# A change to a kernel

A Trainium2 kernel in raw Bass. Each change is traced through the code before it is run; then its result is given, and at the end why.

## The inputs

From the reference program:

~~~python
D_MODEL = 2048
BATCH = 1
SEQ = 256
DEPTH = 2
CHUNK = 64
N_A = DEPTH // 2
N_B = DEPTH - N_A
CONV_WIDTH = 31
SB_HEADS = 16
SB_HEAD_DIM = D_MODEL // SB_HEADS
Q_BLOCK = 128
PEER_HEADS = 8
N_KEYS = 128
N_EXPERTS = N_KEYS * N_KEYS
PEER_TOPK = 16
D_QUERY = 256
D_QHALF = D_QUERY // 2
TOKEN_BLOCK = 128
ALPHA = (2.0 * DEPTH) ** 0.25
DEEPNORM_BETA = (8.0 * DEPTH) ** -0.25
LN_EPS = 1e-5
kernel_name = "yoco_conformer_stickbreaking_peer"
_drawn_inputs = setup_inputs
def setup_inputs(seed: int = 0) -> dict:
    key = jax.random.key(seed)
    ks = jax.random.split(key, 20)
    D = D_MODEL
    f32 = jnp.float32
    nrm = lambda k, shape, scale: jax.random.normal(k, shape, f32) * scale
    return {
        "x": jax.random.normal(ks[0], (BATCH, SEQ, D), f32),
        "conv_w_in": nrm(ks[1], (N_A, D, 2 * D), D ** -0.5),
        "conv_b_in": nrm(ks[2], (N_A, 2 * D), 0.02),
        "conv_w_dw": nrm(ks[3], (N_A, CONV_WIDTH, 1, D), CONV_WIDTH ** -0.5),
        "conv_b_dw": nrm(ks[4], (N_A, D), 0.02),
        "conv_ln_g": 1.0 + nrm(ks[5], (N_A, D), 0.02),
        "conv_ln_b": nrm(ks[6], (N_A, D), 0.02),
        "conv_w_out": nrm(ks[7], (N_A, D, D), D ** -0.5 * DEEPNORM_BETA),
        "conv_b_out": nrm(ks[8], (N_A, D), 0.02),
        "attn_w_kv": jnp.concatenate([
            nrm(ks[9], (D, D), D ** -0.5),
            nrm(ks[10], (D, D), D ** -0.5 * DEEPNORM_BETA)], axis=1),
        "attn_w_q": nrm(ks[11], (N_B, D, D), D ** -0.5),
        "attn_w_o": nrm(ks[12], (N_B, D, D), D ** -0.5 * DEEPNORM_BETA),
        "peer_w_q": nrm(ks[13], (DEPTH, D, PEER_HEADS * D_QUERY), D ** -0.5),
        "peer_sub_keys": nrm(ks[14], (DEPTH, PEER_HEADS, 2, N_KEYS, D_QHALF), D_QHALF ** -0.5),
        "peer_u": nrm(ks[15], (DEPTH, N_EXPERTS, D), D ** -0.5),
        "peer_v": nrm(ks[16], (DEPTH, N_EXPERTS, D), DEEPNORM_BETA),
        "ln_g": 1.0 + nrm(ks[17], (DEPTH, 2, D), 0.02),
        "ln_b": nrm(ks[18], (DEPTH, 2, D), 0.02),
    }
def setup_inputs(seed=0):
    import zlib
    import numpy as np
    out = dict(_drawn_inputs(seed))
    spreads = {}
    factors = {}
    for name, (base, spread) in spreads.items():
        noise = np.random.default_rng([zlib.crc32(name.encode()), seed]).standard_normal(out[name].shape)
        drawn = base * np.exp(spread * noise) if base else spread * noise
        out[name] = __import__('jax').numpy.asarray(drawn.astype(out[name].dtype))
    for name, factor in factors.items():
        out[name] = (out[name] * factor).astype(out[name].dtype)
    return out
~~~

## The kernel

This version passes the check below. Parts that the changes do not touch are left out, as marked.

~~~python
from contextlib import ExitStack
import concourse.bass as bass
from concourse import mybir
F32 = mybir.dt.float32
F32R = mybir.dt.float32r
U32 = mybir.dt.uint32
ALU = mybir.AluOpType
ACT = mybir.ActivationFunctionType
AX_X = mybir.AxisListType.X
P = 128
LN_EPS = 1e-5
TOPK = 16
RING = 4
U_RING = 8
TURNED = (1, 5)
G_RING = 6
D_RING = 4
BATCH = 4
# ... lines 19 to 24 stand in the diff
LN_HEAD = 9
HEAD_STEPS = 31
PART_LOGITS = 1
# ... lines 28 to 36 left out
def build(nc, x, conv_w_in, conv_b_in, conv_w_dw, conv_b_dw, conv_ln_g, conv_ln_b, conv_w_out, conv_b_out,
          attn_w_kv, attn_w_q, attn_w_o, peer_w_q, peer_sub_keys, peer_u, peer_v, ln_g, ln_b, out):
    _, S, D = x.shape
    KC = D // P
    TB = S // P
# ... lines 42 to 44 left out
    LAYERS, PH, _, NKEY, DQ = peer_sub_keys.shape
    HC = PH * 2
    NEXP = peer_u.shape[1]
    SLOTS = PH * TOPK
    GROUPS = SLOTS // U_RING
    DOTTED = [s for s in range(U_RING) if s not in TURNED]
    NT, ND = len(TURNED), len(DOTTED)
    HALF = D // 2
# ... lines 53 to 58 stand in the diff
        return HEAD_STEPS * h + (PART_STEPS if h >= EARLY_HEADS else 0)
    def part_at(tb, half):
        n = 2 * tb + half
        return HEAD_STEPS * (PH if n else EARLY_HEADS) + PART_STEPS * n
    Q = D // 512
    PANELS = 8
    assert TB == 2 and KC == 16 and Q == 4 and NKEY == P and DQ == P and HC == KC
    P_OUT, P_WQ = 2 * PANELS, [3 * PANELS, 8 * PANELS]
    P_K, P_V, P_Q, P_O = 4 * PANELS, 5 * PANELS, 6 * PANELS, 7 * PANELS
# ... lines 68 to 72 left out
    U_K, U_V, U_Q, U_O = first_half(P_K), first_half(P_V), first_half(P_Q), first_half(P_O)
    TOKEN_MAJOR = (range(U_OUT, U_OUT + HALVES), range(U_V, U_V + HALVES), range(U_O, U_O + HALVES))
    with ExitStack() as ctx:
        def sb(name, shape, dt=F32):
            return ctx.enter_context(nc.sbuf_tensor(name, shape, dt))
        def sem(name):
            return ctx.enter_context(nc.semaphore(name))
        ps = ctx.enter_context(nc.psum_tensor("ps", [P, 8, 512], F32))
# ... lines 81 to 88 left out
        work = sb("work", [P, 20480])
# ... lines 90 to 99 left out
        stats = sb("stats", [P, TB, Q, 6])
        mv = sb("mv", [P, TB, 2])
        lnv = sb("lnv", [P, TB, 3])
        index = sb("index", [P, TB, SLOTS], U32)
        index_v = sb("index_v", [P, TB, SLOTS], U32)
# ... lines 105 to 107 left out
        coef = sb("coef", [P, TB, SLOTS])
# ... lines 109 to 172 left out
        hot = view(16384, SLOTS, TOPK)
# ... lines 174 to 185 left out
        u_row = [sem(f"u_row{i}") for i in range(U_RING)]
        g_row = [sem(f"g_row{i}") for i in range(G_RING)]
        v_all = [sem(f"v_all{i}") for i in range(D_RING)]
# ... lines 189 to 195 left out
        w_rounded, w_split = sem("w_rounded"), sem("w_split")
# ... lines 197 to 207 left out
        ln_steps = [sem(f"ln_steps{i}") for i in range(4)]
# ... lines 209 to 214 left out
        index_copied, pool_tick = sem("index_copied"), sem("pool_tick")
        u_used = sem("u_used")
        dot_x_turned, dot_x_taken = sem("dot_x_turned"), sem("dot_x_taken")
# ... lines 218 to 223 stand in the diff
        set_made, set_weighed, set_weighed_pool = sem("set_made"), sem("set_weighed"), sem("set_weighed_pool")
        set_used = sem("set_used")
        numbers_ready, numbers_taken = sem("numbers_ready"), sem("numbers_taken")
# ... lines 227 to 234 left out
        v_tab = peer_v.rearrange("l e (c d) -> (l e c) d", c=2)
        def panel_chan(slot):
            return ring[:, slot, :].rearrange("p (c n) -> p c n", c=KC)
        def panel_tok(slot):
            return ring[:, slot, :].rearrange("p (c n) -> p c n", c=2)
# ... lines 240 to 243 left out
        def raw_half(u):
            slot, m = (u // 2) % 2, u % 2
            if any(u in r for r in TOKEN_MAJOR):
                return panel_tok(slot)[:, m, :]
            return panel_chan(slot)[:, :, m * P:(m + 1) * P]
# ... lines 249 to 255 left out
        def turned_banks(h):
            return ps[:, Q + 2 * h:Q + 2 * h + 2, :].rearrange("p a (b c) -> p (a b) c", c=P)
        def add_tile(k):
# ... lines 259 to 264 stand in the diff
            return (Q + 2) * tb
        def mix_bank(tb, b):
            return 2 * tb + b
        def add_sum(tb):
            return ps[:, Q * tb:Q * tb + Q // 2, :].rearrange("p a b -> p (a b)")
# ... lines 270 to 278 left out
        def _(sp):
            for tb in range(TB):
                sp.dma_start(x_tok[:, tb, :], x[0, tb * P:(tb + 1) * P, :]).then_inc(x_loaded, 16)
            def by_columns(w):
                return w.rearrange("(c p) n -> p c n", p=P)
            def load_chan(w, n, col):
                sp.dma_start(panel_chan(n % RING), by_columns(w)[:, :, col:col + 256]).then_inc(panel[n % RING], 16)
            def load_rows(n):
                if n and n % 2 == 0:
                    sp.wait_ge(ln_steps[n - 1], TB * LN_STEPS)
                for i, w in enumerate((ln_g, ln_b)):
                    sp.dma_start(ln_rows[:, i, :], w[n // 2, n % 2:n % 2 + 1, :].partition_broadcast(P)) \
                      .then_inc(rows_loaded, 16)
            def load_keys(layer):
                sp.dma_start(sk_raw, peer_sub_keys[layer].rearrange("h c k d -> k (h c) d")).then_inc(sk_loaded, 16)
            sp.dma_start(vec_raw[0:NB_IN, :], conv_b_in.rearrange("l (r p) -> (l r) p", p=P)).then_inc(vec_loaded, 16)
            for i, w in enumerate((conv_b_dw, conv_ln_g, conv_ln_b)):
                at = NB_IN + i * KC
                sp.dma_start(vec_raw[at:at + KC, :], w.rearrange("l (r p) -> (l r) p", p=P)).then_inc(vec_loaded, 16)
            taps_by_row = conv_w_dw.rearrange("l w o (c p) -> (l w o c) p", p=P)
            RT = W * KC // 4
            sp.dma_start(taps_raw[0:RT, :, :], taps_by_row.rearrange("(r q) p -> q r p", q=RT)).then_inc(vec_loaded, 16)
# ... lines 301 to 303 left out
            sp.dma_start(bias_row[0:1, :], conv_b_out).then_inc(bias_loaded, 16)
            load_keys(0)
            with sp.Fori(1, 2 * PANELS // RING) as i:
                for s in range(RING):
                    sp.wait_ge(proj, 2 * RING * i + (2 * s - 2 * RING + (2 if s % 2 else 3)))
                    sp.dma_start(panel_chan(s), by_columns(w_in)[:, :, bass.ds(i * 512 + ((s % 2) * D + (s // 2) * 256), 256)]) \
                      .then_inc(panel[s], 16)
            def load_split(w, n, p, token_major=False, col=0):
                local = n - P_OUT
                if local < 2:
                    sp.wait_ge(proj, IN_HALVES - 5 + local)
                elif n >= P_K + 2 or n < P_K:
                    sp.wait_ge(w_split, 2 * (local - 1))
# ... lines 317 to 320 left out
                sp.dma_start(to, src).then_inc(panel[local % 2], 16)
            for p in range(PANELS):
                load_split(conv_w_out[0], P_OUT + p, p, True)
                if p == 1:
                    sp.wait_ge(pe_conv, 1)
                    load_rows(0)
            for p in range(PANELS):
                load_split(peer_w_q[0], P_WQ[0] + p, p)
            def load_v(layer):
                rows = peer_v[layer]
                full = NKEY // D_RING - 1
                sp.wait_ge(ln_steps[2 * layer], TB * LN_STEPS)
                with sp.Fori(0, full) as i:
                    for k in range(D_RING):
                        sp.wait_ge(d_used, i * D_RING + (layer * NKEY + k + 1))
                        sp.dma_start(all_v[:, k, :], rows[bass.ds(i * (D_RING * P) + k * P, P), HALF:D]).then_inc(v_all[k], 16)
                sp.wait_ge(mix_taken, 2 + BATCHES * TB * (layer + 1))
                for k in range(D_RING):
                    row = full * D_RING + k
                    if k == 2:
                        sp.wait_ge(d_used, D_RING + layer * NKEY + full * D_RING)
                        load_rows(2 * layer + 1)
                    if k >= 2:
                        sp.wait_ge(d_used, D_RING + layer * NKEY + row - 1)
                    sp.dma_start(last_v[:, k % 2, :], rows[row * P:(row + 1) * P, HALF:D]).then_inc(v_last[k % 2], 16)
            load_v(0)
            sp.wait_ge(d_used, D_RING + NKEY)
# ... lines 348 to 354 left out
            for p in range(PANELS):
                load_split(attn_w_o[0], P_O + p, p, True)
                if p == 2:
                    sp.wait_ge(o_split, HEADS)
                    load_keys(1)
            for p in range(PANELS):
                load_split(peer_w_q[1], P_WQ[1] + p, p)
            load_v(1)
            for tb in range(TB):
                for half in range(2):
                    sp.wait_ge(ln_steps[3], LN_STEPS * tb + LN_HEAD + 2 * half + 2)
                    cols = slice(half * (D // 2), (half + 1) * (D // 2))
                    sp.dma_start(out[0, tb * P:(tb + 1) * P, cols], x_tok[:, tb, cols]).then_inc(stored, 16)
            sp.wait_ge(stored, 16 * TB * 2)
        @block.gpsimd
        def _(pool):
            pool.memset(ones[:, :], 1.0).then_inc(consts, 1)
# ... lines 372 to 385 left out
            pool.sem_inc(pool_free, 1)
# ... lines 387 to 389 left out
            def convolve(first, last):
                with pool.Fori(first, last) as i:
                    pool.wait_ge(glu_done, i * 4 + 5)
                    pool.sem_inc(pool_tick, 1)
                    pool.wait_ge(pool_fed, i * 2 + 2)
                    pool.sem_inc(pool_tick, 1)
                    pool.wait_ge(pool_steps, i * STEPS + STEPS)
                    pool.sem_inc(pool_tick, 1)
                    pool.tensor_scalar(pool_sum, pool_pad[:, 0:S], pool_tap[:, 0:1], pool_tap[:, W:W + 1],
                                       ALU.mult, ALU.add).then_inc(pool_steps, 1)
                    product(1).then_inc(pool_steps, 1)
                    for w in range(1, W):
# ... lines 402 to 404 left out
                        pool.tensor_tensor(out=pool_sum, in0=pool_sum, in1=pool_prod[:, w % 3, :], op=ALU.add).then_inc(pool_steps, 1)
                    pool.wait_ge(pool_steps, i * STEPS + 2 * STEPS)
                    pool.sem_inc(pool_tick, 1)
                    chunk = conv[:, bass.ds(i * 4, 1), :].rearrange("p a b -> p (a b)")
# ... lines 409 to 415 left out
            def split_half(u):
                pool.wait_ge(w_rounded, u + 1)
                pool.wait_ge(proj, buffer_free(u))
                whole = u in TOKEN_MAJOR[0]
                for q in range(Q):
                    part = slice(q * 512, (q + 1) * 512) if whole else (slice(None), slice(q * Q, (q + 1) * Q))
                    last = pool.tensor_tensor(out=half_as(w_lo, u)[:, part] if whole else half_as(w_lo, u)[:, part[1], :],
                                              in0=raw_half(u)[:, part] if whole else raw_half(u)[:, part[1], :],
                                              in1=(half_as(w_hi, u)[:, part] if whole else half_as(w_hi, u)[:, part[1], :]).bitcast(F32),
                                              op=ALU.subtract)
                last.then_inc(w_split, 1)
            for u in range(2):
                split_half(U_OUT + u)
            for layer in range(LAYERS):
                pool.wait_ge(w_split, U_WQ[layer])
                def copy_numbers(half, tb, slots, copies):
                    pool.tensor_copy(index_now[:, half, :], index[:, tb, slots]).then_inc(index_copied, 1)
                    pool.wait_ge(index_copied, copies)
                    pool.sem_inc(pool_tick, 1)
                def gather_tile(half, s, turns, uses):
                    if s in TURNED:
                        pool.wait_ge(u_turned, turns + (2 * TURNED.index(s) + 2))
                    else:
                        pool.wait_ge(u_used, uses + (DOTTED.index(s) + 1))
                    pool.sem_inc(pool_tick, 1)
                    pool.indirect_dma_start(
                        u_tile(s), None, u_tab,
# ... lines 443 to 449 stand in the diff
                    else:
                        copy_numbers(half, tb, bass.ds(i * (2 * U_RING) + first, U_RING), i * 2 + copies)
                    for s in range(U_RING):
                        gather_tile(half, s, n * (2 * NT) if i is None else i * (4 * NT) + n * (2 * NT),
                                    n * ND if i is None else i * (2 * ND) + n * ND)
                opening = layer * TB * GROUPS
                for u in range(HALVES):
                    split_half(U_WQ[layer] + u)
# ... lines 458 to 464 stand in the diff
                for s in range(2, RING):
                    gather_tile(0, s, opening * 2 * NT, opening * ND)
                pool.wait_ge(proj, 2 * (P_WQ[layer] + PANELS))
                for s in range(RING, U_RING):
                    gather_tile(0, s, opening * 2 * NT, opening * ND)
                gather_group(0, 1, 1)
                with pool.Fori(0, GROUPS // 4 - 1) as i:
                    for half in range(2):
                        gather_group(0, 2 + half, half, i)
                for tb, part in ((0, 1), (1, 0), (1, 1)):
                    pool.wait_ge(route[layer], part_at(tb, part) + PART_INDEX)
                    with pool.Fori(0, GROUPS // 4) as i:
                        for half in range(2):
# ... lines 478 to 484 stand in the diff
                        add_tile(n % G_RING), None, v_tab,
                        bass.IndirectOffsetOnAxis(ap=index_v[:, n % TB, n // TB:n // TB + 1], axis=0)).then_inc(g_row[n % G_RING], 16)
                for n in range(G_RING):
                    if n == 2:
                        pool.wait_ge(h_steps, 2 + 2 * NT * GROUPS * TB * (layer + 1))
                    gather_add(n)
                pool.wait_ge(slot_taken, layer * TB + 2)
                for r in range(ROUNDS):
# ... lines 493 to 498 left out
                    if r < FIRST_ADDS:
                        gather_add(G_RING + r)
                for n in range(G_RING + FIRST_ADDS, OPEN_GATHERS):
                    gather_add(n)
                def gather_adds(half, first_slot, count, copies, n):
                    pool.tensor_copy(index_add[:, half, :, 0:count], index_v[:, :, first_slot]).then_inc(index_copied, 1)
                    pool.wait_ge(index_copied, copies)
                    pool.sem_inc(pool_tick, 1)
                    for k in range(TB * count):
                        pool.wait_ge(g_used, n + k)
                        pool.sem_inc(pool_tick, 1)
# ... lines 510 to 521 stand in the diff
            pe.sem_inc(u_turned, 2 * NT)
            pe.sem_inc(h_steps, 2)
            pe.sem_inc(set_used, SETS)
            def turn_x(n):
                for tb in range(TB):
                    if n == 0 and tb == 0:
                        pe.wait_ge(x_loaded, 16 * TB)
                    for j in range(KC // 4):
                        if n:
                            pe.wait_ge(ln_steps[n - 1], LN_STEPS * tb + LN_HEAD + j + 1)
                        for c in range(4):
                            mm = pe.transpose(ps[:, Q * tb + j, c * P:(c + 1) * P],
                                              x_tok[:, tb, (4 * j + c) * P:(4 * j + c + 1) * P], ident[:, :])
                        mm.then_inc(xt_ready, 1)
            def passes(k, u, hi, lo, cols, x_cols):
                for w, xx in ((w_hi, hi), (w_hi, lo), (w_lo, hi)):
                    yield half_as(w, u)[:, k, cols] if cols is not None else half_as(w, u), xx[:, k, x_cols]
            def multiply_chan(u, j):
                for k in range(KC):
                    for t, (w, xx) in enumerate(passes(k, u, x_hi, x_lo, slice(0, P), slice(0, S))):
                        mm = pe.matmul(ps[:, j, 0:S], w, xx, start=(k == 0 and t == 0), stop=(k == KC - 1 and t == 2))
                mm.then_inc(proj, 1)
            def split_chan(u0, taken0):
                with pe.Fori(0, HALVES // 8) as i:
                    for j in range(8):
                        pe.wait_ge(w_split, i * 8 + (u0 + j + 1))
                        pe.wait_ge(chunk_taken, i * 8 + (taken0 + j + 1))
                        multiply_chan(u0 + j, j)
            def split_tok(u0, hi, lo, ready, add):
                def multiply(k, tb):
                    for q in range(Q):
                        if k == KC - 1 and q:
                            mm.then_inc(bank_sum, 1)
                        for t, (w, xx) in enumerate(passes(k, u0 + k, hi, lo, None, slice(tb * P, (tb + 1) * P))):
                            mm = pe.matmul(ps[:, Q * tb + q, :], xx, w[:, q * 512:(q + 1) * 512],
                                           start=(not add and k == 0 and t == 0), stop=(k == KC - 1 and t == 2),
                                           skip_group_check=True)
                    return mm
                for k in range(KC):
                    pe.wait_ge(w_split, u0 + k + 1)
# ... lines 562 to 568 left out
            def residual(tb, q):
                return pe.matmul(ps[:, Q * tb + q, :], alpha_ident[:, :], x_tok[:, tb, q * 512:(q + 1) * 512],
# ... lines 571 to 614 left out
            for n, k in enumerate(CONV_ORDER):
                if n == EARLY_SUMS:
                    pe.wait_ge(glu_done, 4 + KC)
                    pe.wait_ge(bias_loaded, 16)
                    for b in range(6):
                        if b >= Q:
                            wait_shifted(pe, PE_CHUNKS[b - Q])
# ... lines 622 to 634 left out
            def peer(layer):
# ... lines 636 to 644 left out
                with pe.Fori(0, PANELS // RING) as i:
                    for s in range(RING):
                        for m in range(2):
                            j = 2 * s + m
                            pe.wait_ge(w_split, i * 8 + (U_WQ[layer] + j + 1))
# ... lines 650 to 666 left out
                def turn_coef(tb):
                    pe.wait_ge(numbers_taken, (layer + 1) * TB)
                    pe.wait_ge(coef_done, layer * TB + tb + 1)
                    pe.transpose(ps[:, coef_bank(tb), 0:P], coef[:, tb, :], ident[:, :]).then_inc(slot_ready, 1)
# ... lines 671 to 746 left out
                for i in range(full):
                    for k in range(D_RING):
                        pe.wait_ge(v_all[k], (layer * full + i + 1) * 16)
                        weigh(i * D_RING + k, all_v[:, k, :]).then_inc(d_used, 1)
                for k in range(D_RING):
                    pe.wait_ge(v_last[k % 2], (2 * layer + k // 2 + 1) * 16)
                    mm = weigh(full * D_RING + k, last_v[:, k % 2, :]).then_inc(d_used, 1)
# ... lines 754 to 760 left out
            for t in range(-2, HEADS + 3):
                if t + 2 < HEADS:
                    h = t + 2
                    pe.wait_ge(w_split, U_Q + h + 1)
# ... lines 765 to 798 left out
            for b in range(6):
                if b == 4:
                    pe.wait_ge(o_split, HEADS)
                residual(b // Q, b % Q)
# ... lines 803 to 805 left out
        def _(act):
            act.sem_inc(chunk_taken, 8)
            act.sem_inc(mix_taken, 2)
            act.sem_inc(u_taken, 2)
            act.sem_inc(score_taken, 8)
            def take_x(n):
                for b in range(8):
                    tb, j = b // Q, b % Q
                    act.wait_ge(xt_ready, 8 * n + b + 1)
                    to = x_hi if n else x_chan
                    act.activation(to[:, 4 * j:4 * j + 4, tb * P:(tb + 1) * P],
                                   ps[:, b, :].rearrange("p (a b) -> p a b", a=4), ACT.Copy).then_inc(xt_taken, 1)
            def norm(n, tb):
                if tb == 0 or n % 2:
                    act.preload_act_table(ACT.Sqrt)
                v = lnv[:, tb, :]
                act.wait_ge(ln_steps[n], LN_STEPS * tb + 6)
                act.activation(v[:, 1:2], v[:, 0:1], ACT.Sqrt).then_inc(ln_act[n], 1)
            def round_half(u):
                if u % 2 == 0:
                    n = P_OUT + u // 2
                    act.wait_ge(panel[n % 2], 16 * landed(n))
                act.wait_ge(proj, buffer_free(u))
                act.activation(half_as(w_hi, u), raw_half(u), ACT.Copy).then_inc(w_rounded, 1)
            def exp_of(layer, tb, half):
                act.wait_ge(route[layer], part_at(tb, half) + PART_LOGITS)
                part = logits[:, half * (PH // 2):(half + 1) * (PH // 2), :]
# ... lines 833 to 846 left out
            with act.Fori(0, KC // 4) as i:
                for b in range(4):
                    act.wait_ge(proj, i * 8 + (2 * b + 2))
                    act.sem_inc(act_tick, 1)
                    act.wait_ge(glu_done, i * 4 + (b + 3))
                    act.sem_inc(act_tick, 1)
                    act.activation(sig[:, b % 2, :], ps[:, b, S:2 * S], ACT.Sigmoid,
                                   bias=vec[:, bass.ds(i * 4 + (KC + b), 1)]).then_inc(sig_ready, 1)
# ... lines 855 to 859 left out
            for k in CONV_ORDER[KC // 2:]:
                if k == CONV_ORDER[-1]:
                    act.wait_ge(pe_conv, 2)
                    for u in range(2):
                        round_half(U_OUT + u)
# ... lines 865 to 882 left out
            def peer(layer):
# ... lines 884 to 911 left out
                def gelu_of(tb):
                    n = layer * TB + tb
                    act.wait_ge(u_used, ND * (1 + (n + 1) * GROUPS))
                    act.wait_ge(h_taken, NT * (1 + (n + 1) * GROUPS))
                    act.activation(coef[:, tb, :], coef[:, tb, :], ACT.Gelu).then_inc(gelu_done, 1)
# ... lines 917 to 936 left out
                def take_turned(tb, i):
                    for e in range(NT):
                        n = (layer * TB + tb) * GROUPS * NT + e
                        for h in range(2):
                            act.wait_ge(u_turned, i * (2 * NT) + (2 * NT + 2 * n + h + 1))
                            act.sem_inc(act_tick, 1)
                            act.wait_ge(h_steps, i * (2 * NT) + (2 * n + h + 1))
                            act.sem_inc(act_tick, 1)
# ... lines 945 to 955 left out
                with act.Fori(12, GROUPS) as i:
# ... lines 957 to 973 left out
                with act.Fori(0, DOUBLE) as i:
# ... lines 975 to 977 left out
                with act.Fori(2 * DOUBLE, GROUPS) as i:
# ... lines 979 to 983 left out
                def weigh_set(i, m):
                    act.wait_ge(set_made, i * SETS + (layer * ROUNDS * SETS + m + 1))
                    for k in range(PAIR):
                        last = act.activation(hot_set[:, m, 0, k, :], hot_set[:, m, 0, k, :], ACT.Copy,
                                              scale=by_slot[:, 1, 2, bass.ds(i * (SETS * PAIR) + (m * PAIR + k), 1)])
# ... lines 989 to 995 left out
                with act.Fori(0, 1) as i:
                    weigh_round(i, True)
                with act.Fori(1, ROUNDS) as i:
# ... lines 999 to 1009 stand in the diff
                c = u - 2
                if c < U_V:
                    act.wait_ge(proj, IN_HALVES + c + 1)
                    act.activation(k_t[:, c - U_K, :], ps[:, c % 8, 0:S], ACT.Copy).then_inc(chunk_taken, 1)
                elif c == U_Q - 1:
                    act.wait_ge(first_sum, 2)
                    for b in range(8):
                        if b == Q:
                            act.wait_ge(proj, 2 * P_Q)
                        act.activation(v_tok[:, b // Q, (b % Q) * 512:(b % Q + 1) * 512], ps[:, b, :], ACT.Copy).then_inc(v_taken, 1)
            act.preload_act_table_set("natural_log_exp_and_others")
            for t in range(-1, HEADS + 3):
                if t + 3 < HEADS + 2:
                    round_half(U_Q + t + 3)
                if t + 1 < HEADS:
                    h = t + 1
                    act.wait_ge(proj, IN_HALVES + U_Q + h + 1)
# ... lines 1027 to 1047 left out
            for u in range(2, HALVES):
                round_half(U_O + u)
            peer(1)
        @block.vector
        def _(dve):
            dve.sem_inc(u_used, ND)
            dve.sem_inc(h_taken, NT)
            dve.sem_inc(g_used, G_RING)
            dve.sem_inc(glu_done, 4)
# ... lines 1057 to 1063 left out
            def gated(i, b, to):
                dve.wait_ge(sig_ready, i * 4 + (b + 1))
                dve.scalar_tensor_tensor(out=to, in0=ps[:, b, 0:S], scalar=column(i * 4 + b),
                                         in1=sig[:, b % 2, :], op0=ALU.add, op1=ALU.mult).then_inc(glu_done, 1)
# ... lines 1068 to 1073 left out
            def chunk_steps(i, b, at, pad, e, shift):
# ... lines 1075 to 1078 left out
                dve.tensor_scalar(acc_c[:, e, :], pad[:, 0:S], tap_c[:, e, 0:1],
                                  column(i * 4 + (NB_IN + b)), ALU.mult, ALU.add).then_inc(conv_steps, 1)
                chunk = conv[:, bass.ds(i * 4 + b, 1), :].rearrange("p a b -> p (a b)")
                for w in range(1, W):
                    dve.wait_ge(conv_steps, at + (1 + w))
                    dve.scalar_tensor_tensor(out=acc_c[:, e, :] if w < W - 1 else chunk, in0=pad[:, w:w + S], scalar=tap_c[:, e, w:w + 1],
                                             in1=acc_c[:, e, :], op0=ALU.mult, op1=ALU.add).then_inc(conv_steps, 1)
# ... lines 1086 to 1096 left out
            def convolve_last():
# ... lines 1098 to 1110 left out
                for n, k in enumerate(PE_CHUNKS):
                    dve.wait_ge(pe_conv, n + 1)
                    dve.scalar_tensor_tensor(out=conv[:, k, :], in0=ps[:, Q + n, 0:S], scalar=vec[:, NB_IN + k:NB_IN + k + 1], in1=pilot,
                                             op0=ALU.add, op1=ALU.subtract).then_inc(shifted, 1)
# ... lines 1115 to 1132 left out
            dve.scalar_tensor_tensor(out=ch_rstd[:, 0, :], in0=ps[:, 6, 0:S], scalar=LN_EPS, in1=ch_msq,
                                     op0=ALU.add, op1=ALU.subtract).then_inc(ch_steps, 1)
# ... lines 1135 to 1151 left out
            def split_half(u):
                dve.wait_ge(w_rounded, u + 1)
                dve.wait_ge(proj, buffer_free(u))
                dve.tensor_tensor(out=half_as(w_lo, u), in0=raw_half(u), in1=half_as(w_hi, u).bitcast(F32),
                                  op=ALU.subtract).then_inc(w_split, 1)
# ... lines 1157 to 1164 left out
            dve.wait_ge(w_split, U_OUT + 2)
            for u in range(2, HALVES):
                split_half(U_OUT + u)
                if u + 2 < KC:
                    conv_low(u + 2)
# ... lines 1170 to 1177 stand in the diff
                dve.tensor_scalar(lnv[:, tb, 0:1], mv[:, tb, 1:2], LN_EPS, None, ALU.add).then_inc(ln_steps[n], 1)
                dve.wait_ge(rows_loaded, 32 * (n + 1))
                for c in range(2):
                    cols = slice(c * HALF, (c + 1) * HALF)
                    of = ps[:, Q * tb + 2 * c:Q * tb + 2 * c + 2, :].rearrange("p a b -> p (a b)")
                    dve.scalar_tensor_tensor(out=of, in0=of, scalar=mv[:, tb, 0:1], in1=ln_rows[:, 0, cols],
                                             op0=ALU.subtract, op1=ALU.mult).then_inc(ln_steps[n], 1)
                dve.wait_ge(ln_act[n], tb + 1)
                dve.reciprocal(lnv[:, tb, 2:3], lnv[:, tb, 1:2]).then_inc(ln_steps[n], 1)
                dve.wait_ge(ln_steps[n], at + LN_HEAD)
                for q in range(Q):
                    cols = slice(q * 512, (q + 1) * 512)
                    dve.scalar_tensor_tensor(out=x_tok[:, tb, cols], in0=ps[:, Q * tb + q, :], scalar=lnv[:, tb, 2:3],
                                             in1=ln_rows[:, 1, cols], op0=ALU.mult, op1=ALU.add).then_inc(ln_steps[n], 1)
# ... lines 1192 to 1207 left out
            def route_keys(layer, h):
                dve.wait_ge(score_taken, 8 + HC * layer + 2 * h + 2)
                top16(lambda r: key_s[:, r // 2, 2 * h + r % 2, :], lambda r: key_i[:, r // 2, 2 * h + r % 2, :],
                      lambda r: score[:, r // 2, (2 * h + r % 2) * NKEY:(2 * h + r % 2 + 1) * NKEY], 2 * TB, head_at(h), route[layer])
            def route_pairs(layer, h):
                done = route[layer]
                at = head_at(h) + 20
                dve.tensor_tensor(out=pair_s[:, :, :].rearrange("p t (a b) -> p t a b", a=TOPK),
                                  in0=key_s[:, :, 2 * h, :].unsqueeze(3).to_broadcast([P, TB, TOPK, TOPK]),
                                  in1=key_s[:, :, 2 * h + 1, :].unsqueeze(2).to_broadcast([P, TB, TOPK, TOPK]),
                                  op=ALU.add).then_inc(done, 1)
                dve.wait_ge(done, at + 1)
                top16(lambda r: best_s[:, r, h, :], lambda r: best_j[:, r, h, :], lambda r: pair_s[:, r, :], TB, at + 1, done)
            HH, HS = PH // 2, SLOTS // 2
            def part_numbers(layer, tb, half):
# ... lines 1223 to 1237 left out
            def part_key(layer, tb, half, c):
                done = route[layer]
                at = part_at(tb, half) + 6 + 3 * c
                slots = slice(half * HS, (half + 1) * HS)
                keys = key_f[:, half * (HC // 2):(half + 1) * (HC // 2), :].rearrange("p (h c) k -> p h c k", c=2)
# ... lines 1243 to 1250 left out
                dve.tensor_reduce(row_e[:, tb, c, slots], hot_s, AX_X, ALU.add).then_inc(done, 1)
                dve.wait_ge(done, at + 3)
            def part_index(layer, tb, half):
                done = route[layer]
                at = part_at(tb, half)
                heads, slots = slice(half * HH, (half + 1) * HH), slice(half * HS, (half + 1) * HS)
                dve.scalar_tensor_tensor(out=row_f[:, 0, slots], in0=row_e[:, tb, 0, slots], scalar=float(NKEY), in1=row_e[:, tb, 1, slots],
                                         op0=ALU.mult, op1=ALU.add).then_inc(done, 1)
                dve.wait_ge(done, at + 13)
                dve.tensor_scalar(index[:, tb, slots], row_f[:, 0, slots], float(layer * NEXP), None, ALU.add).then_inc(done, 1)
                dve.tensor_scalar(index_v[:, tb, slots], row_f[:, 0, slots], 2.0, float(2 * layer * NEXP), ALU.mult, ALU.add).then_inc(done, 1)
                dve.wait_ge(route_exp, 2 * TB * layer + 2 * tb + half + 1)
                dve.tensor_reduce(gsum[:, 0, heads], logits[:, heads, :], AX_X, ALU.add).then_inc(done, 1)
# ... lines 1264 to 1269 left out
            def x_low(n):
                for b in range(8):
                    tb, j = b // Q, b % Q
                    dve.wait_ge(xt_taken, 8 * n + b + 1)
                    part = (slice(None), slice(4 * j, 4 * j + 4), slice(tb * P, (tb + 1) * P))
                    dve.tensor_tensor(out=x_lo[part], in0=ps[:, b, :].rearrange("p (a b) -> p a b", a=4),
                                      in1=x_hi[part].bitcast(F32), op=ALU.subtract).then_inc(x_split, 1)
            def peer(layer):
                def sublayer_sum(tb, q):
                    if q < Q - 1:
                        dve.wait_ge(bank_sum, ((Q - 1) * TB) * 2 * layer + (Q - 1) * tb + q + 1)
                    elif tb == 0:
                        dve.wait_ge(first_sum, 2 * layer + 1)
                    else:
                        dve.wait_ge(proj, 2 * P_WQ[layer])
# ... lines 1285 to 1292 stand in the diff
                def dot(tb, s, landed_at, slot):
                    dve.wait_ge(u_row[s], landed_at)
                    dve.scalar_tensor_tensor(out=u_tile(s), in0=u_tile(s), scalar=1.0, in1=x_tok[:, tb, :],
                                             op0=ALU.mult, op1=ALU.mult, accum_out=coef[:, tb, slot]).then_inc(u_used, 1)
                def take_dot(tb, e, steps, slot):
                    dve.wait_ge(h_steps, steps)
                    block = ps[:, 2 + e, 0:P]
                    dve.scalar_tensor_tensor(out=block, in0=block, scalar=1.0, in1=ident[:, :],
                                             op0=ALU.mult, op1=ALU.mult, accum_out=coef[:, tb, slot]).then_inc(h_taken, 1)
                def dots(tb, first, last):
                    base = (layer * TB + tb) * GROUPS
                    with dve.Fori(first, last) as i:
                        for s in range(U_RING):
                            if s in TURNED:
                                e = TURNED.index(s)
                                take_dot(tb, e, i * (2 * NT) + (2 * ((base - 1) * NT + e) + 4), bass.ds(i * U_RING + s - U_RING, 1))
                            else:
                                dot(tb, s, i * 16 + (base + 1) * 16, bass.ds(i * U_RING + s, 1))
                def last_dot(tb, e):
                    s = TURNED[e]
                    take_dot(tb, e, 2 * (((layer * TB + tb + 1) * GROUPS - 1) * NT + e) + 4, slice(SLOTS - U_RING + s, SLOTS - U_RING + s + 1))
                def opening_dots(tb, first, last):
                    for s in range(first, last):
                        if s not in TURNED:
                            dot(tb, s, ((layer * TB + tb) * GROUPS + 1) * 16, slice(s, s + 1))
                        elif tb:
                            last_dot(tb - 1, TURNED.index(s))
# ... lines 1320 to 1329 stand in the diff
                        dve.wait_ge(mix_ready, layer * BATCHES + b - 1)
                    if layer and b < 2:
                        dve.wait_ge(set_used, SETS + layer * ROUNDS * SETS)
# ... lines 1333 to 1356 left out
                opening_dots(0, RING, U_RING)
# ... lines 1358 to 1380 left out
                dots(0, 13, GROUPS)
                opening_dots(1, 0, U_RING)
# ... lines 1383 to 1392 left out
                dve.wait_ge(numbers_taken, (layer + 1) * TB)
                dve.wait_ge(mix_ready, (layer + 1) * BATCHES)
                for e in range(NT):
# ... lines 1396 to 1423 stand in the diff
                    split_half(U_Q + t + 3)
                if 0 <= t - 2 < HEADS:
                    h = t - 2
# ... lines 1427 to 1437 left out
                if 0 <= t - 1 < HEADS:
# ... lines 1439 to 1441 left out
                    dve.scalar_tensor_tensor(out=s, in0=att[:, h % 5, :], scalar=0.0, in1=s,
                                             op0=ALU.max, op1=ALU.add).then_inc(z_soft, 1)
# ... lines 1444 to 1459 left out
            for u in range(2, HALVES):
                split_half(U_O + u)
# ... lines 1462 to 1478 left out
~~~

## The check

Each version is built for the chip and then run in the instruction-level simulator with its race detector on. The run must end, and the outputs must be finite and agree with the reference within bounds. A version can fail by a data race, a semaphore race, a deadlock, NaN or inf, wrong values, a read of memory that it has not written, or a refusal by the build. The simulator fills memory that was never written with NaN and refuses most reads of bytes that still belong to an earlier tile. The race detector takes semaphore waits and drains, with what follows from them, as order. Queue order serves between TensorE's matmuls and transposes, except in the row-tile case below; on another engine it does not order a compute instruction's write after an earlier compute instruction's read, whatever the distance. It also counts as data races, when nothing orders them, two engines on one PSUM bank and 32-partition quadrant, reads included; two matmuls from different row tiles of one tiling mode into one bank and quadrant; and two Pool instructions in which different Q7 cores both read or both write the same 16 partitions, the cores being counted from each operand's start partition. A wait on an engine's compute instruction covers its earlier compute instructions. Most reads of SBUF or PSUM bytes last written under another tensor's name are refused, padding included.

## Change 1, to the kernel above

~~~diff
--- before.py
+++ after.py
@@ -19,6 +19,7 @@
 SETS = 4
 PAIR = 2
 FIRST_ADDS = 10
+TAIL = 12
 OPEN_GATHERS = 24
 DOUBLE = 2
 LN_STEPS = 13
@@ -53,6 +54,8 @@
     TILES = TB * SLOTS
     BATCHES = P // BATCH
     ROUNDS = P // (SETS * PAIR)
+    LOOP_ADDS = (TILES - TAIL) // G_RING // 2 * 2 * G_RING
+    V_COPIES = (LOOP_ADDS - OPEN_GATHERS) // G_RING
     ALPHA = (2.0 * LAYERS) ** 0.25
     SCALE = float(P) ** -0.5
     def head_at(h):
@@ -218,6 +221,8 @@
         u_turned, u_taken = sem("u_turned"), sem("u_taken")
         h_steps, h_taken = sem("h_steps"), sem("h_taken")
         g_used, d_used = sem("g_used"), sem("d_used")
+        tail_row = [sem(f"tail_row{i}") for i in range(TAIL)]
+        dense_stats = sem("dense_stats")
         gelu_done, coef_done = sem("gelu_done"), sem("coef_done")
         slot_ready, slot_taken = sem("slot_ready"), sem("slot_taken")
         hot_made, hot_ready = sem("hot_made"), sem("hot_ready")
@@ -259,6 +264,8 @@
             if k < 4:
                 return work[:, 16384 + k * HALF:16384 + (k + 1) * HALF]
             return more_add[:, k - 4, :]
+        def tail_tile(j):
+            return work[:, j * HALF:(j + 1) * HALF]
         def dense_bank(tb, q):
             return Q * tb + q
         def coef_bank(tb):
@@ -443,7 +450,7 @@
                         bass.IndirectOffsetOnAxis(ap=index_now[:, half, s:s + 1], axis=0)).then_inc(u_row[s], 16)
                 def gather_group(tb, group, half, i=None):
                     n = (layer * TB + tb) * GROUPS + group
-                    copies = layer * (TB * GROUPS + SLOTS // 3 + 1 - OPEN_GATHERS // G_RING) + tb * GROUPS + group + 1
+                    copies = layer * (TB * GROUPS + V_COPIES) + tb * GROUPS + group + 1
                     first = group * U_RING
                     if i is None:
                         copy_numbers(half, tb, slice(first, first + U_RING), copies)
@@ -458,7 +465,7 @@
                     if u == HALVES - 2:
                         pool.wait_ge(route[layer], part_at(0, 0) + PART_INDEX)
                         pool.wait_ge(w_split, U_WQ[layer] + HALVES - 2)
-                        copy_numbers(0, 0, slice(0, U_RING), layer * (TB * GROUPS + SLOTS // 3 + 1 - OPEN_GATHERS // G_RING) + 1)
+                        copy_numbers(0, 0, slice(0, U_RING), layer * (TB * GROUPS + V_COPIES) + 1)
                         for s in range(2):
                             gather_tile(0, s, opening * 2 * NT, opening * ND)
                 pool.wait_ge(w_split, U_WQ[layer] + HALVES)
@@ -478,7 +485,7 @@
                             gather_group(tb, part * (GROUPS // 2) + half, half, i)
                 per = G_RING // TB
                 opened = OPEN_GATHERS // G_RING
-                copied = layer * (TB * GROUPS + SLOTS // per + 1 - opened) + TB * GROUPS - opened
+                copied = layer * (TB * GROUPS + V_COPIES) + TB * GROUPS - opened
                 def gather_add(n):
                     pool.wait_ge(g_used, layer * TILES + n + 1)
                     pool.indirect_dma_start(
@@ -510,12 +517,22 @@
                         pool.indirect_dma_start(
                             add_tile(k), None, v_tab,
                             bass.IndirectOffsetOnAxis(ap=index_add[:, half, k % TB, k // TB:k // TB + 1], axis=0)).then_inc(g_row[k], 16)
-                with pool.Fori(opened // 2, SLOTS // (2 * per)) as i:
+                with pool.Fori(opened // 2, LOOP_ADDS // (2 * G_RING)) as i:
                     for half in range(2):
                         gather_adds(half, bass.ds(i * (2 * per) + half * per, per), per, i * 2 + (copied + half + 1),
                                     i * (2 * G_RING) + (layer * TILES + half * G_RING + 1))
-                rest = SLOTS // per * per
-                gather_adds(0, slice(rest, SLOTS), SLOTS - rest, copied + SLOTS // per + 1, layer * TILES + TB * rest + 1)
+                for n in range(LOOP_ADDS, TILES - TAIL):
+                    gather_add(n)
+                pool.wait_ge(d_used, D_RING + (layer + 1) * NKEY)
+                for j in range(TAIL):
+                    n = TILES - TAIL + j
+                    pool.indirect_dma_start(
+                        tail_tile(j), None, v_tab,
+                        bass.IndirectOffsetOnAxis(ap=index_v[:, n % TB, n // TB:n // TB + 1], axis=0)).then_inc(tail_row[j], 16)
+                if layer == 0:
+                    pool.wait_ge(w_split, U_K)
+                    for u in range(2):
+                        split_half(U_K + u)
         @block.tensor
         def _(pe):
             pe.sem_inc(d_used, D_RING)
@@ -999,11 +1016,12 @@
                     weigh_round(i, False)
                 with act.Fori(ROUNDS - 1, ROUNDS) as i:
                     take_round(i, 1)
-                for tb in range(TB):
-                    norm(2 * layer + 1, tb)
+                norm(2 * layer + 1, 0)
+                if layer == 0:
+                    for u in range(2):
+                        round_half(U_K + u)
+                norm(2 * layer + 1, 1)
             peer(0)
-            for u in range(2):
-                round_half(U_K + u)
             take_x(2)
             for u in range(U_K + 2, U_Q + 2):
                 round_half(u)
@@ -1170,8 +1188,12 @@
             def norm(n, tb, wait_bank):
                 at = LN_STEPS * tb
                 for q in range(Q):
-                    wait_bank(q)
-                    dve.bn_stats(stats[:, tb, q, :], ps[:, Q * tb + q, :]).then_inc(ln_steps[n], 1)
+                    if n % 2 and q >= Q // 2:
+                        dve.wait_ge(dense_stats, (n // 2 + 1) * TB * (Q // 2))
+                        dve.sem_inc(ln_steps[n], 1)
+                    else:
+                        wait_bank(q)
+                        dve.bn_stats(stats[:, tb, q, :], ps[:, Q * tb + q, :]).then_inc(ln_steps[n], 1)
                 dve.wait_ge(ln_steps[n], at + 4)
                 dve.bn_aggr(mv[:, tb, :], stats[:, tb, :, :]).then_inc(ln_steps[n], 1)
                 dve.wait_ge(ln_steps[n], at + 5)
@@ -1285,8 +1307,6 @@
                 def mixer_sum(tb, q):
                     if q == 0:
                         dve.wait_ge(g_used, G_RING + (layer + 1) * TILES - 1 + tb)
-                    if q == Q // 2:
-                        dve.wait_ge(d_used, D_RING + (layer + 1) * NKEY)
                 for tb in range(TB):
                     norm(2 * layer, tb, lambda q: sublayer_sum(tb, q))
                 x_low(1 + 2 * layer)
@@ -1320,10 +1340,10 @@
                 def weights(tb):
                     dve.wait_ge(gelu_done, layer * TB + tb + 1)
                     dve.tensor_tensor(out=coef[:, tb, :], in0=coef[:, tb, :], in1=gate[:, tb, :], op=ALU.mult).then_inc(coef_done, 1)
-                def add(k, tb, n, slot):
-                    dve.wait_ge(g_row[k], n[0])
+                def add(landed_in, tile, tb, n, slot):
+                    dve.wait_ge(landed_in, n[0])
                     dve.wait_ge(g_used, n[1])
-                    dve.scalar_tensor_tensor(out=add_sum(tb), in0=add_tile(k), scalar=coef[:, tb, slot], in1=add_sum(tb),
+                    dve.scalar_tensor_tensor(out=add_sum(tb), in0=tile, scalar=coef[:, tb, slot], in1=add_sum(tb),
                                              op0=ALU.mult, op1=ALU.add).then_inc(g_used, 1)
                 def masks(b):
                     if layer or b:
@@ -1396,28 +1416,41 @@
                     last_dot(1, e)
                 weights(1)
                 mask_round(0)
-                uses = [-(-(TILES - k) // G_RING) for k in range(G_RING)]
+                uses = [-(-(TILES - TAIL - k) // G_RING) for k in range(G_RING)]
+                def ring_add(n):
+                    k = n % G_RING
+                    add(g_row[k], add_tile(k), n % TB, ((layer * uses[k] + n // G_RING + 1) * 16, G_RING + layer * TILES + n - 1),
+                        slice(n // TB, n // TB + 1))
                 for n in range(ROUNDS):
                     if n:
                         mask_round(n)
                     else:
                         dve.wait_ge(x_scaled, (layer + 1) * TB)
                     if n < FIRST_ADDS:
-                        add(n % G_RING, n % TB, ((layer * uses[n % G_RING] + n // G_RING + 1) * 16, G_RING + layer * TILES + n - 1),
-                            slice(n // TB, n // TB + 1))
-                with dve.Fori(0, (TILES - FIRST_ADDS) // G_RING) as i:
+                        ring_add(n)
+                turns = (TILES - TAIL - FIRST_ADDS) // G_RING - 1
+                with dve.Fori(0, turns) as i:
                     for m in range(G_RING):
                         n = FIRST_ADDS + m
                         k = n % G_RING
-                        add(k, n % TB, (i * 16 + (layer * uses[k] + n // G_RING + 1) * 16, i * G_RING + (G_RING + layer * TILES + n - 1)),
+                        add(g_row[k], add_tile(k), n % TB,
+                            (i * 16 + (layer * uses[k] + n // G_RING + 1) * 16, i * G_RING + (G_RING + layer * TILES + n - 1)),
                             bass.ds(i * (G_RING // TB) + n // TB, 1))
+                for n in range(FIRST_ADDS + turns * G_RING, TILES - TAIL):
+                    ring_add(n)
+                dve.wait_ge(d_used, D_RING + (layer + 1) * NKEY)
+                for tb in range(TB):
+                    for q in range(Q // 2, Q):
+                        dve.bn_stats(stats[:, tb, q, :], ps[:, Q * tb + q, :]).then_inc(dense_stats, 1)
+                for j in range(TAIL):
+                    n = TILES - TAIL + j
+                    add(tail_row[j], tail_tile(j), n % TB, ((layer + 1) * 16, G_RING + layer * TILES + n - 1), slice(n // TB, n // TB + 1))
                 for tb in range(TB):
                     norm(2 * layer + 1, tb, lambda q: mixer_sum(tb, q))
             peer(0)
-            dve.wait_ge(w_split, U_K)
-            split_half(U_K)
             x_low(2)
-            for u in range(U_K + 1, U_Q + 2):
+            dve.wait_ge(w_split, U_K + 2)
+            for u in range(U_K + 2, U_Q + 2):
                 split_half(u)
             for t in range(-1, HEADS + 3):
                 if t + 3 < HEADS + 2:
~~~

### Trace

1. The hunks in order.
 - `TAIL = 12`.
 - `LOOP_ADDS`, `V_COPIES`: counts for Pool loops.
 - New semaphores `tail_row[12]`, `dense_stats`.
 - `tail_tile(j)`: `work` columns 1024j to 1024j+1023, so 0 to 12287.
 - `copies`, the opening `copy_numbers` and `copied` use `V_COPIES`.
 - Pool: shorter add loop, `gather_add` for the last ring tiles, a `d_used` wait, twelve tail gathers, and in layer 0 `split_half(U_K)`, `split_half(U_K+1)`.
 - ACT: the two `round_half` calls move between the two norms.
 - DVE `norm`: for odd n and q of 2 or 3, a wait on `dense_stats` and `dve.sem_inc(ln_steps[n], 1)` replace `bn_stats`.
 - `mixer_sum` loses its `d_used` wait.
 - DVE `add` takes semaphore and tile; the adds become opening, loop, ring rest, dense statistics, tail.
 - After `peer(0)`, DVE no longer splits U_K and U_K+1.

2. Counts. TILES = 256, so LOOP_ADDS = 244 // 6 // 2 * 12 = 240 and V_COPIES = 216 // 6 = 36. The Pool loop is `Fori(2, 20)`, 18 trips of two copies, 36. In layer 0 `copied` = 32 - 4 = 28; trip 2 half 0 waits 4 + 28 + 1 = 33, and trip 19 half 1 waits 38 + 28 + 2 = 68. Layer 1's first copy waits 68 + 1. The counts agree.

3. Ring gathers and adds. `gather_add(n)` waits `g_used` at `layer * TILES + n + 1`, which is 6 initial plus the add of tile n-6. For n = 240 that is 241 in layer 0, and the loop's last, tile 239, waits 19*12 + 6 + 1 + 5 = 240. On DVE `turns` = 234 // 6 - 1 = 38, covering tiles 10 to 237; 238 to 243 follow through `ring_add`. `uses` is 41 for k = 0 to 3 and 40 for k = 4 and 5, matching the last ring tile 243. The row counts hold in layer 1 as well.

4. Tail. Tiles 244 to 255 have a semaphore each, waited at 16 and then 32. DVE's `wait_ge(g_used, G_RING + layer * TILES + n - 1)` orders each read-modify-write of `add_sum(tb)` two tiles apart. `index_v` is read directly, as the opening gathers do, after the `PART_INDEX` wait.

5. Does `tail_tile` overlay live bytes? Pool waits `d_used` at `D_RING + (layer + 1) * NKEY`, which ends every PE `weigh` of the layer. SP starts the K panels after the same value, `sp.wait_ge(d_used, D_RING + NKEY)`, into `ring`. Whether `ring` lies inside `work[0:12288]` stands in the lines left out, 81 to 99 and 109 to 172. Nothing printed settles it, so it stays a risk without a finding.

6. The early K halves. ACT's `round_half(U_K)` comes after `norm(1, 0)` has waited `ln_steps[1] >= 6`, hence after the tail adds. It needs panel K, which needs `d_used` only. Pool's split waits `w_rounded`, and `w_split` goes to 33 and 34 from Pool; DVE then waits U_K + 2 = 34 before its own splits. SP's wait for P_K + 2 is 34. DVE's `norm(1, 1)` waits `ln_act` 2, which follows the rounds and not Pool. No cycle is found. The Pool operands are SBUF views, legal for that engine.

7. Dense statistics. Banks Q*tb + 2 and 3 are read after `d_used` reaches its final value, so the sums are complete. Four increments per layer give `dense_stats` 4 and 8; `norm` waits `(n // 2 + 1) * 4`, equal to 4 for n = 1 and 8 for n = 3. The `bn_aggr` inputs are therefore complete: `ln_steps >= at + 4` needs both remaining `bn_stats` and both bare increments.

8. The bare increments, against readers that wait at intermediate values. `ln_steps[1]` counts thirteen per block: four statistics, aggregate, epsilon add, two products, reciprocal (9), then four `x_tok` writes (10 to 13). PE's `turn_x` waits `LN_STEPS * tb + LN_HEAD + j + 1`, which is 10, 11, 12, 13 for tb = 0, each meant to mean that quarter q of `x_tok[:, 0]` is written.

9. Can tb = 1 move the count early? After the wait at 9, DVE issues the four `scalar_tensor_tensor` writes of 512 columns with no wait behind them. Next comes `norm` for tb = 1: `wait_ge(g_used, ...)` for the last add, which DVE must have passed or which completes quickly, two `bn_stats` queued behind the writes, then `wait_ge(dense_stats, 4)`. That value was reached before the tail adds, and the aggregate of tb = 0 already depended on it. Then two `dve.sem_inc(ln_steps[1], 1)`.

10. When does `sem_inc` take effect? The Trainium skill's page on PSUM states that semaphore operations run on the sequencer and wait only for earlier instructions to be dispatched, so an increment on a sequencer instruction is no completion signal. The engine queue is eight deep; four writes and two `bn_stats` fit in it. Neither wait in between depends on these four writes: `g_used` final is reached by add 255, issued before both norms, and `dense_stats` before that.

11. By hand: `ln_steps[1]` stands at 9 with the four writes in flight. The two bare increments make it 11. PE's waits at 10 and 11 are then met with `x_tok[:, 0, 0:1024]` possibly unwritten, and the transposes read it. In the earlier code all thirteen increments came attached to engine instructions, so 10 could only follow the first write. Now either the write or the bare increment can meet the wait. In layer 1, SP's output waits at 11 and 13 on `ln_steps[3]` have the same defect.

12. Does anything restore order? The next DVE wait, `ln_steps >= 17`, stands after the `sem_inc` calls. ACT's wait at 6 for tb = 0 is safe because no bare increment of tb = 1 precedes it, and its wait at 19 needs the whole chain. Only the waits at 10 to 13 are exposed.

13. Weighing. Counts, tail ordering and the moved splits close. The overlay of `tail_tile` with `ring` is undecided. The bare increments on `ln_steps` are visible in printed lines: a wait meant for a data write can be met by an unrelated sequencer increment. What remains uncertain is whether the simulator treats `sem_inc` as completing in order behind the engine's work. The forecast is a semaphore race on `ln_steps[1]`.

Verdict before the run: it fails with a semaphore race (chance of passing: 37 in 100).

### Result

The version failed with a semaphore race.

~~~text
SemaphoreRace: PE (I-5755) waits for semaphore $158 ln_steps1 >= 10, which can be met by DVE (I-14967) (incremented it to 1), DVE (I-14968) (incremented it to 2), DVE (I-14970) (incremented it to 3), DVE (I-14972) (incremented it to 4), DVE (I-14974) (incremented it to 5), DVE (I-14976) (incremented it to 6), DVE (I-14978) (incremented it to 7), DVE (I-14979) (incremented it to 8), DVE (I-14981) (incremented it to 9), DVE (I-14983) (incremented it to 10) and also by DVE (I-14967) (incremented it to 1), DVE (I-14968) (incremented it to 2), DVE (I-14970) (incremented it to 3), DVE (I-14972) (incremented it to 4), DVE (I-14974) (incremented it to 5), DVE (I-14976) (incremented it to 6), DVE (I-14978) (incremented it to 7), DVE (I-14979) (incremented it to 8), DVE (I-14981) (incremented it to 9), DVE (I-14991) (incremented it to 16), DVE (I-14993) (incremented it to 17): on hardware the wait
~~~

## Trying a fix

Step 11 found this fault. PE I-5755 is the `turn_x` wait for `ln_steps1 >= 10`; I-14983 is the first `x_tok` write, while I-14991 and I-14993, raising it to 16 and 17, are the bare increments. These must follow completion of all earlier counts. The message is cut.

~~~diff
--- before.py
+++ after.py
@@ -1191,4 +1191,5 @@
                     if n % 2 and q >= Q // 2:
                         dve.wait_ge(dense_stats, (n // 2 + 1) * TB * (Q // 2))
+                        dve.wait_ge(ln_steps[n], at + q)
                         dve.sem_inc(ln_steps[n], 1)
                     else:
~~~

For `tb` = 1 the new waits are 15 and 16, so both bare increments follow the four `x_tok` writes and the two attached statistics. For `tb` = 0 they are 2 and 3. Layer 1 runs the same lines. All values come from earlier DVE increments, so no total changes and no cycle arises. The remaining risk is a hidden race over `tail_tile` or the early K halves, whose storage stands partly in left-out lines. Chance of passing: 72 in 100.

The patched version passed the check.

The run confirms that the waits clear the race and that no other fault stops this check; it was not run on a chip. The patch cures the fault and keeps the change. "These must follow completion of all earlier counts" asks too much: for PE's waits, 13 would do. The wait at 15 gives up no DVE overlap, since the wait at 17 follows anyway; the one at 16 adds nothing. No other printed place needs mending.

## Why change 1 failed

Where every increment is 1, as on `ln_steps`, an increment that a wait did not count is safe only when ordered after that wait or after the increments it counted. By the Trainium skill's PSUM page, a sequencer semaphore operation waits only for dispatch of earlier instructions. Before the change, each increment came with the completion of its DVE instruction, in order. A chip would therefore be exposed to stale `x_tok` too (not run).

The trace in hindsight. Steps 9 to 11 decided it, and they hold. Step 5 left open whether `tail_tile` overlays live bytes, because the views of `work` are left out; the patched version leaves those tiles and their `d_used` wait as they were and passes, which clears them for this check. Step 13's doubt, whether the checker treats `sem_inc` as completing in order behind the engine, is settled by the message: it does not. The `ln_steps[3]` defect of step 11 is not named in the message; its arithmetic holds, and the patched lines in `norm` serve both layers.

To carry over. When an engine instruction that carried a semaphore increment is replaced by a bare `sem_inc` to keep a count, check every wait on intermediate values of that semaphore: the bare increment can arrive while earlier engine writes counted by the same semaphore are still in flight.
